# A change to a kernel

A Trainium2 kernel in Tile for eight cores. Each change is traced through the code before it is run; then its result is given, and at the end why.

## The inputs

From the reference program:

~~~python
D_MODEL = 1024
BATCH = 1
SEQ = 256
DEPTH = 2
HEAD_DIM = 64
MLA_HEADS = 4
MLA_Q_LORA = 256
MLA_KV_LORA = 128
MLA_NOPE = 64
MLA_ROPE = 32
MLA_V = 64
DIL_HEADS = 6
DIL_PATTERNS = ((128, 1), (512, 4), (2048, 16))
NSA_HEADS = 6
NSA_KV_GROUPS = 2
NSA_CMP_BLOCK = 32
NSA_CMP_STRIDE = 16
NSA_CMP_HIDDEN = 256
NSA_SEL_BLOCK = 64
NSA_TOP_N = 16
NSA_WINDOW = 512
Q_BLOCK = 128
MIX_WIDTH = (MLA_HEADS + DIL_HEADS + NSA_HEADS) * HEAD_DIM
D_FF = ((8 * D_MODEL // 3 + 255) // 256) * 256
ROPE_THETA = 10000.0
LN_EPS = 1e-5
RMS_EPS = 1e-6
NEG_INF = -1e30
FORCE_SCORE = 1e4
IN_SPLITS = (
    MLA_Q_LORA, MLA_KV_LORA, MLA_ROPE,
    DIL_HEADS * HEAD_DIM, DIL_HEADS * HEAD_DIM, DIL_HEADS * HEAD_DIM,
    NSA_HEADS * HEAD_DIM,
) + (NSA_KV_GROUPS * HEAD_DIM,) * 6 + (NSA_HEADS * 3,)
IN_WIDTH = sum(IN_SPLITS)
kernel_name = 'hybrid_mla_dilated_nsa_macaron_deepnorm'
_drawn_inputs = setup_float32
def setup_float32(seed: int = 0) -> dict:
    key = jax.random.key(0)
    k = jax.random.split(key, 14)
    beta = (8 * DEPTH) ** -0.25
    def nrm(kk, shape, scale):
        return jax.random.normal(kk, shape, jnp.float32) * scale
    return {
        'x': nrm(k[0], (BATCH, SEQ, D_MODEL), 1.0),
        'ffn_w_in': nrm(k[1], (DEPTH, 2, D_MODEL, 2 * D_FF), D_MODEL ** -0.5),
        'ffn_w_out': nrm(k[2], (DEPTH, 2, D_FF, D_MODEL), beta * D_FF ** -0.5),
        'ln_gain': 1.0 + nrm(k[3], (DEPTH, 3, D_MODEL), 0.02),
        'ln_bias': nrm(k[4], (DEPTH, 3, D_MODEL), 0.02),
        'w_in': nrm(k[5], (DEPTH, D_MODEL, IN_WIDTH), D_MODEL ** -0.5),
        'w_out': nrm(k[6], (DEPTH, MIX_WIDTH, D_MODEL), beta * MIX_WIDTH ** -0.5),
        'mla_q_norm': 1.0 + nrm(k[7], (DEPTH, MLA_Q_LORA), 0.02),
        'mla_kv_norm': 1.0 + nrm(k[8], (DEPTH, MLA_KV_LORA), 0.02),
        'mla_w_uq': nrm(k[9], (DEPTH, MLA_Q_LORA, MLA_HEADS * (MLA_NOPE + MLA_ROPE)), MLA_Q_LORA ** -0.5),
        'mla_w_ukv': nrm(k[10], (DEPTH, MLA_KV_LORA, MLA_HEADS * (MLA_NOPE + MLA_V)), MLA_KV_LORA ** -0.5),
        'nsa_cmp_pos': nrm(k[11], (DEPTH, 2, NSA_CMP_BLOCK, HEAD_DIM), 0.1),
        'nsa_cmp_w1': nrm(k[12], (DEPTH, 2, NSA_CMP_BLOCK * HEAD_DIM, NSA_CMP_HIDDEN),
                          (NSA_CMP_BLOCK * HEAD_DIM) ** -0.5),
        'nsa_cmp_w2': nrm(k[13], (DEPTH, 2, NSA_CMP_HIDDEN, HEAD_DIM), NSA_CMP_HIDDEN ** -0.5),
    }
def setup_float32(seed=0):
    import zlib
    import numpy as np
    out = dict(_drawn_inputs(seed))
    spreads = {}
    factors = {'mla_q_norm': 8.0, 'mla_kv_norm': 8.0, 'nsa_cmp_pos': 7.023}
    for name, (base, spread) in spreads.items():
        noise = np.random.default_rng([zlib.crc32(name.encode()), seed]).standard_normal(out[name].shape)
        drawn = base * np.exp(spread * noise) if base else spread * noise
        out[name] = __import__('jax').numpy.asarray(drawn.astype(out[name].dtype))
    for name, factor in factors.items():
        out[name] = (out[name] * factor).astype(out[name].dtype)
    return out
def setup_inputs():
    return {k: jnp.asarray(v).astype(jnp.bfloat16) for k, v in setup_float32(0).items()}
~~~

## The kernel

This version passes the check below. Parts that the changes do not touch are left out, as marked.

~~~python
import numpy as np
import ml_dtypes
import concourse.bass as bass
from concourse import mybir
BF = mybir.dt.bfloat16
F32 = mybir.dt.float32
H = mybir.dt.float16
ACT = mybir.ActivationFunctionType
OP = mybir.AluOpType
AX = mybir.AxisListType
ENG = mybir.EngineType
NC = 8
S = 256
D = 1024
T = 32
U = 16
# ... lines 17 to 29 left out
def _const_tables():
    r64 = np.zeros((128, 128), np.float32)
# ... lines 32 to 43 left out
    sel = np.zeros((128, 128), np.float32)
# ... lines 45 to 47 left out
    rr = np.zeros((128, 128), np.float32)
# ... lines 49 to 88 left out
def kernel(tc, ins, outs):
# ... lines 90 to 98 left out
    ):
        _body(tc, ins, outs, wp, fwp, ap_, one, pk, pp, pw)
def _body(tc, ins, outs, wp, fwp, ap_, one, pk, pp, pw):
    nc = tc.nc
    mm = nc.tensor.matmul
# ... lines 104 to 112 left out
    def after(later, earlier):
        tc.add_manual_dep(
            later.ins,
            earlier.ins.name,
            mybir.DependencyInfo(mybir.DependencyClass.Sync, mybir.DependencyReason.DATA),
            reason="bulk load behind an exchange",
        )
    def ps(dt=F32, w=512):
        return pp.tile([128, w], dt, name="ps", tag="ps")
# ... lines 122 to 127 left out
    def load_ffn(l, f, first=False):
# ... lines 129 to 134 left out
        for h in range(n):
            for c in range(2):
                insts.append(
# ... lines 138 to 145 left out
        insts.append(dma(out=wo[:, 0:2, :], in_=so[0:256, :].rearrange("(k p) f -> p k f", p=128)))
        insts.append(dma(out=wo[:96, 2, :], in_=so[256:352, :]))
        return (wi, wo), insts
    W = {}
    G = {}
# ... lines 151 to 166 left out
    r64, r32, sel, rr = (ct[:, i, :] for i in range(4))
# ... lines 168 to 171 left out
    def load_attn(l):
# ... lines 173 to 175 left out
        def ld(nm, c0, c1, n=2):
            t = wp.tile([128, 8, c1 - c0], BF, name=nm)
            q = 8 // n
            for h in range(n):
                insts.append(
                    dma(
                        out=t[:, q * h : q * h + q, :],
                        in_=wl[h * q * 128 : (h + 1) * q * 128, c0:c1].rearrange("(k p) f -> p k f", p=128),
                    )
                )
# ... lines 186 to 194 stand in the diff
        insts.append(dma(out=a["uk"][:], in_=ins["mla_w_ukv"][l]))
        a["uq"] = wp.tile([128, 2, 384], BF, name="uq")
        insts.append(dma(out=a["uq"][:], in_=ins["mla_w_uq"][l].rearrange("(k p) f -> p k f", p=128)))
        a["w2"] = wp.tile([64, 2, 4, 64], BF, name="w2")
        for v in range(2):
            insts.append(dma(out=a["w2"][:, v, :, :], in_=ins["nsa_cmp_w2"][l, v].rearrange("(q p) f -> p q f", p=64)))
        a["wo"] = wp.tile([128, 8, D], BF, name="awo")
        for h in range(4):
            insts.append(
# ... lines 204 to 209 left out
    A0, G["a0"] = load_attn(0)
    W[0, 1], G["f01"] = load_ffn(0, 1)
    eps_ln = wp.tile([128, 1], F32, name="eps_ln")
    eps_rms = wp.tile([128, 1], F32, name="eps_rms")
    nc.gpsimd.memset(eps_ln[:], 1e-5)
    nc.gpsimd.memset(eps_rms[:], 1e-6)
# ... lines 216 to 218 left out
    o1024, o128, o256, zeros = (ones[:, i, :] for i in range(4))
# ... lines 220 to 222 left out
    nc.vector.tensor_scalar(qident[:], ident, 0.25, None, op0=OP.mult)
    xT = [ap_.tile([128, 8, 8, U], H, name=f"xT{h}") for h in range(2)]
    def x_chunk(kq):
        p_ = ps(BF, 1024)
# ... lines 227 to 235 left out
        nc.scalar.copy(xT[1][:, :, 2 * kq : 2 * kq + 2, :], src[:, 1])
# ... lines 237 to 239 left out
    def warm(n):
        for _ in range(n):
            mm(w_[:], lhsT=warm_t[:, 0:128], rhs=warm_t[:], start=True, stop=True, skip_group_check=True)
    warm(14)
    class Exchange:
# ... lines 245 to 253 left out
        def send(self, i, src, pattern="R p f -> S p R f", kind="repeat"):
            self.inc[i] = self.cc.remote_dma_broadcast_einops(
                self.dsts[i], src, remote_sem=self.cc.sems[i], **{kind: pattern}
            )
        def wait(self, i):
            self.cc.wait_inc(self.cc.sems[i], self.inc[i], acquire=[self.dsts[i]])
    def ffn(W_, xT, xo, l, j, mode, first=None, mid=None):
# ... lines 261 to 264 left out
        def f1(h, m, ks):
            if (h, m) not in f:
                if first:
                    b = f[1 - h, m][0] if (1 - h, m) in f else ps()
                    f[h, m] = (b, 256 * h)
                else:
                    f[h, m] = (ps(), 0)
            b, o = f[h, m]
            m0, n = MT[m]
            for off in (0, 1):
                for k in ks:
                    mm(
# ... lines 277 to 281 left out
                        skip_group_check=True,
                    )
        def silu(h, m):
# ... lines 285 to 292 left out
            ev = nc.vector.tensor_tensor(hid[h, m][:n, :], sg[:n, :], u, op=OP.mult)
# ... lines 294 to 296 left out
        def f2(h, ms):
            if h not in y:
                y[h] = [ps(), ps()]
            for c in range(8):
                for m in ms:
                    n = MT[m][1]
                    mm(
# ... lines 304 to 308 left out
                        skip_group_check=True,
# ... lines 310 to 323 left out
        if mode == "attn":
            xb = ap_.tile([128, 8, T], H, name="xba")
            xl = ap_.tile([128, 8, T], H, name="xl")
            hv = lambda t, h: t[:, :, h * U : (h + 1) * U]
        else:
            xb = ap_.tile([128, 2, 8, U], H, name="xb")
            xl = None
# ... lines 331 to 340 left out
        with Exchange(*views) as ex:
# ... lines 342 to 352 left out
            if first:
# ... lines 354 to 372 left out
                ex.wait(0)
                ex.wait(1)
                warm(2)
                z = ps()
                for h in range(2):
                    for i in range(8):
                        mm(z[:, h * 128 : h * 128 + 128], lhsT=qident[:], rhs=rcv[h][:, i, :], start=(i == 0), stop=(i == 7))
                v = lambda t: t[:].rearrange("p c (h t) -> p h c t", h=2)
                gen = ln_full(z, xo_box[0], v(xb), l, j, v(xl))
# ... lines 382 to 385 left out
            else:
# ... lines 387 to 394 left out
                ex.wait(0)
# ... lines 396 to 402 left out
                ex.wait(1)
# ... lines 404 to 420 left out
                if mode != "attn":
                    ex.wait(2)
# ... lines 423 to 428 left out
                if mode != "attn":
                    ex.wait(3)
# ... lines 431 to 434 left out
        return new, xb, xl, dst if mode == "gather" else None, [hid["ev"]] + fev
    lnev = []
    def ln_full(z, xo, xb, l, j, want_lo=None):
        def hct(ap):
            return ap.rearrange("p (h c t) -> p h c t", h=2, t=U)
        zf = ap_.tile([128, 256], F32, name="zf")
        zz = ap_.tile([128, 4, 8, U], BF, name="zz")
        nc.vector.scalar_tensor_tensor(
            zf[:], xo[:].rearrange("p h c t -> p (h c t)"), ALPHA, z[:, 0:256], op0=OP.mult, op1=OP.add
        )
        flat = zz[:].rearrange("p a c t -> p (a c t)")
        nc.scalar.activation(flat[:, 256:512], zf[:], ACT.Square)
        nc.vector.tensor_copy(flat[:, 0:256], zf[:])
        st = ps()
        for c in range(8):
            mm(
                st[:, 0 : 4 * U].rearrange("p (a t) -> p a t", t=U),
# ... lines 452 to 457 left out
        def bc(ap):
            return ap.rearrange("p (h t) -> p h t", t=U).unsqueeze(2).broadcast_to([128, 2, 8, U])
        msq = ap_.tile([128, T], F32, name="msq")
        var = ap_.tile([128, T], F32, name="var")
# ... lines 462 to 470 stand in the diff
        gb = gains[:, i : i + 8].unsqueeze(1).unsqueeze(3).broadcast_to([128, 2, 8, U])
        bb = gains[:, 48 + i : 56 + i].unsqueeze(1).unsqueeze(3).broadcast_to([128, 2, 8, U])
        nc.vector.tensor_tensor(xc[:], xc[:], gb, op=OP.mult)
        nc.vector.tensor_tensor(xc[:], xc[:], bc(rstd[:]), op=OP.mult)
        lnev.append(nc.vector.tensor_tensor(xb, xc[:], bb, op=OP.add))
        yield
        xo_n = ap_.tile([128, 2, 8, U], F32, name="xo")
        nc.vector.tensor_tensor(xo_n[:], xc[:], bb, op=OP.add)
        if want_lo is not None:
            nc.vector.tensor_tensor(want_lo, xo_n[:], xb, op=OP.subtract)
        yield xo_n
    def ln_stages(z, xo, xo_n, xb, h, l, j, want_lo=None):
        zf = ap_.tile([128, 8, U], F32, name=f"zf{h}")
        zz = ap_.tile([128, 8, 2, U], BF, name=f"zz{h}")
        nc.vector.scalar_tensor_tensor(zf[:], xo[:, h], ALPHA, z(), op0=OP.mult, op1=OP.add)
        nc.scalar.activation(zz[:, :, 1, :], zf[:], ACT.Square)
        nc.vector.tensor_copy(zz[:, :, 0, :], zf[:])
        yield
        st = ps()
        for c in range(8):
            mm(
                st[:, 0 : 2 * U].rearrange("p (a t) -> p a t", t=U),
# ... lines 493 to 495 left out
                stop=(c == 7),
            )
        msq = ap_.tile([128, U], F32, name=f"msq{h}")
        var = ap_.tile([128, U], F32, name=f"var{h}")
# ... lines 500 to 508 stand in the diff
        gb = gains[:, i : i + 8].unsqueeze(2).broadcast_to([128, 8, U])
        bb = gains[:, 48 + i : 56 + i].unsqueeze(2).broadcast_to([128, 8, U])
        nc.vector.tensor_tensor(xc[:], xc[:], gb, op=OP.mult)
        yield
        nc.vector.tensor_tensor(xc[:], xc[:], rstd[:].unsqueeze(1).broadcast_to([128, 8, U]), op=OP.mult)
        lnev.append(nc.vector.tensor_tensor(xb, xc[:], bb, op=OP.add))
        yield
        nc.vector.tensor_tensor(xo_n[:, h], xc[:], bb, op=OP.add)
        if want_lo is not None:
            nc.vector.tensor_tensor(want_lo, xo_n[:, h], xb, op=OP.subtract)
        yield
    def ln_mid(z, xo, l, j):
        xb = ap_.tile([128, 2, 8, U], H, name="xb")
        dst = [ap_.tile([128, 8, 8, U], H, name=f"xT{h}") for h in range(2)]
        with Exchange(*[t[:].rearrange("p r c t -> p r (c t)") for t in dst]) as ex:
# ... lines 524 to 526 left out
            for h in range(2):
                ex.send(h, xb[:, h].rearrange("p c t -> p (c t)"))
# ... lines 529 to 531 left out
            ex.wait(0)
            ex.wait(1)
        return xo, dst
    def finish_out(xb, h):
        on = wp.tile([U, D], BF, name=f"on{h}", tag="wE" if h else "wD")
        for q in range(2):
            op_ = ps(H, 1024)
            for c in range(4):
                nc.tensor.transpose(op_[:U, c * 128 : (c + 1) * 128], xb[:, h, 4 * q + c, :], identh[:])
            (nc.scalar.copy if q else nc.vector.tensor_copy)(on[:, 512 * q : 512 * q + 512], op_[:U, 0:512])
        return on
    def proj(dst, wt, c0, x_, n=128):
        for k in range(8):
            mm(dst, lhsT=wt[:, k, c0 : c0 + n], rhs=x_[:, k, :], start=(k == 0), stop=(k == 7), skip_group_check=True)
    def proj2(dst, wt, c0, xs, n=128):
        for k in range(8):
            for i, x_ in enumerate(xs):
                mm(
                    dst,
                    lhsT=wt[:, k, c0 : c0 + n],
                    rhs=x_[:, k, :],
                    start=(k == 0 and i == 0),
                    stop=(k == 7 and i == 1),
                    skip_group_check=True,
                )
    def attention(l, a, xb, xl, evs):
        wA, wB, wC, wD, wE = (a[n] for n in ("wA", "wB", "wC", "wD", "wE"))
        def sl(b, i, n=1):
            return b[:, i * T : (i + n) * T]
        def s2(ap):
            return ap
        TB = one.tile([128, 8, T], H, name="TB")
        KB = one.tile([128, 5, 8, T], H, name="KB")
        VB = one.tile([128, 5, 8, T], H, name="VB")
        LB = one.tile([128, 4, 8, T], H, name="LB")
        CB = one.tile([64, 8, 32], H, name="CB")
        with Exchange(TB[:], KB[:], VB[:], LB[:], CB[:]) as ex:
            return attention_body(l, a, xb, xl, evs, wA, wB, wC, wD, wE, sl, s2, TB, KB, VB, LB, CB, ex)
    def attention_body(l, a, xb, xl, evs, wA, wB, wC, wD, wE, sl, s2, TB, KB, VB, LB, CB, ex):
        cst = {}
        kb_ = ps()
        proj(s2(sl(kb_, 3)), wC, 256, xb)
        proj(s2(sl(kb_, 4)), wC, 512, xb)
        for i in range(3):
            proj(s2(sl(kb_, i)), wB, i * 128, xb)
        n = 5 * T
        kbs = pk.tile([128, 7 * T], H, name="kbs")
        nc.scalar.copy(kbs[:, :n], kb_[:, :n])
# ... lines 580 to 594 stand in the diff
        nc.scalar.copy(g3[:], b1[:, 0 : 5 * T])
        ex.send(2, g3[:].rearrange("p (c t) -> p c t", t=T), "R p c t -> S p c R t")
        qb = ps()
        for i in range(3):
            proj(s2(sl(qb, 1 + i)), wD, i * 128, xb)
        for i in range(3):
            for k in range(8):
                for g in range(2):
                    mm(
                        s2(qb[64 * g : 64 * g + 64, (4 + i) * T : (5 + i) * T]),
# ... lines 605 to 608 left out
                        tile_position=(0, 64 * g),
                        skip_group_check=True,
                    )
        qraw = pk.tile([128, 7 * T], H, name="qraw")
        qr = pk.tile([128, 7 * T], H, name="qr")
        qt1 = pk.tile([128, 7 * T], F32, name="t1")
        qt2 = pk.tile([128, 7 * T], F32, name="t2")
# ... lines 616 to 689 stand in the diff
            for v in range(5):
                nc.tensor.transpose(
                    tp[:, v * 128 : (v + 1) * 128],
                    VB[:, v, 4 * h : 4 * h + 4, :].rearrange("p r t -> p (r t)"),
                    identh[:],
                )
# ... lines 696 to 716 stand in the diff
        kl = pk.tile([128, T], H, name="kl")
        qnh = pk.tile([128, 2, T], H, name="qnh")
        qnl = pk.tile([128, 2, T], H, name="qnl")
        qpl = pk.tile([128, T], H, name="qpl")
        uq = a["uq"]
        def q_latent():
# ... lines 723 to 738 stand in the diff
                for j, c_ in enumerate((cqh, cql)):
                    for h in range(4):
                        mm(
                            mq[32 * h : 32 * h + 32, 0:T],
                            lhsT=uq[:, k, h * 96 + 64 : h * 96 + 96],
# ... lines 744 to 746 left out
                            tile_position=(0, 32 * h),
                            skip_group_check=True,
                        )
            for i in range(2):
                for k in range(2):
                    for j, c_ in enumerate((cqh, cql)):
                        for e in range(2):
                            mm(
                                mq[64 * e : 64 * e + 64, (2 + i) * T : (3 + i) * T],
                                lhsT=uq[:, k, (2 * i + e) * 96 : (2 * i + e) * 96 + 64],
                                rhs=c_[:, k, :],
                                start=(k + j == 0),
                                stop=(k + j == 2),
# ... lines 760 to 770 stand in the diff
            mq = cst["mq"]
            nc.vector.tensor_tensor(kl[:], mq[:, 0:T], qraw[:, 0:T], op=OP.subtract)
            nc.vector.tensor_tensor(
                qnl[:], mq[:, 2 * T : 4 * T].rearrange("p (i t) -> p i t", t=T), qnh[:], op=OP.subtract
            )
            nc.vector.tensor_tensor(qt1[:, 0:T], mq[:, 0:T], cosT[:, 0:T], op=OP.mult)
        def q_rot2():
            mq = cst["mq"]
            mm(mq[:, T : 2 * T], lhsT=r32, rhs=qraw[:, 0:T], start=True, stop=False, skip_group_check=True)
            mm(mq[:, T : 2 * T], lhsT=r32, rhs=kl[:], start=False, stop=True, skip_group_check=True)
        def q_tail():
            mq = cst["mq"]
            nc.vector.tensor_tensor(qt2[:, 0:T], mq[:, T : 2 * T], sinT[:, 0:T], op=OP.mult)
            nc.vector.tensor_tensor(qt1[:, 0:T], qt1[:, 0:T], qt2[:, 0:T], op=OP.add)
            nc.vector.tensor_copy(qr[:, 0:T], qt1[:, 0:T])
            nc.vector.tensor_tensor(qpl[:], qt1[:, 0:T], qr[:, 0:T], op=OP.subtract)
# ... lines 787 to 790 left out
        def compress():
            cps = cst["cps"] = ps()
            for j in range(16):
                mm(cps[0:64, 32:33], lhsT=a["w1"][:, j, :], rhs=posT[:, l, j : j + 1], start=(j == 0), stop=(j == 15), skip_group_check=True)
            for j in range(16):
                mm(
                    cps[0:64, 0:30].rearrange("p (g w) -> p g w", g=2),
                    lhsT=a["w1"][:, j, :],
                    rhs=T2[:, :, 2 * j : 2 * j + 16 * 14 + 1 : 16],
                    start=(j == 0),
                    stop=(j == 15),
                    skip_group_check=True,
                )
        def compress2():
            cps = cst["cps"]
            posb = pk.tile([64, 1], F32, name="posb")
            nc.vector.tensor_copy(posb[:], cps[0:64, 32:33])
            nc.vector.tensor_scalar(hz[:], cps[0:64, 0:30], posb[:], None, op0=OP.add)
            nc.vector.tensor_scalar(ht[:], hz[:], -1.0, 80.0, op0=OP.mult, op1=OP.min)
            nc.scalar.activation(ht[:], ht[:], ACT.Exp)
        def compress_tail():
            nc.vector.tensor_scalar(ht[:], ht[:], 1.0, None, op0=OP.add)
            nc.vector.reciprocal(ht[:], ht[:])
            evs.append(nc.vector.tensor_tensor(hsl[:, 0:30], ht[:], hz[:], op=OP.mult))
            ex.send(4, hsl[:])
        KNh = one.tile([128, 2, S], H, name="KNh")
        KNl = one.tile([128, 2, S], H, name="KNl")
# ... lines 818 to 823 stand in the diff
                    for e in range(2):
                        mm(
                            kp[64 * e : 64 * e + 64, i * S : (i + 1) * S].rearrange("p (r t) -> p r t", t=T),
                            lhsT=uk[:, (2 * i + e) * 128 : (2 * i + e) * 128 + 64],
# ... lines 828 to 830 left out
                            tile_position=(0, 64 * e),
                            skip_group_check=True,
                        )
            cst["kp"] = kp
        def mla_kh():
            kp = cst["kp"]
            for i in range(2):
                nc.scalar.copy(KNh[:, i, :], kp[:, i * S : (i + 1) * S])
        def mla_kl():
            for i in range(2):
                nc.vector.tensor_tensor(KNl[:, i, :], cst["kp"][:, i * S : (i + 1) * S], KNh[:, i, :], op=OP.subtract)
        def mla_v():
            vp = ps()
            for h in range(2):
                for j in range(2):
                    mm(
                        vp[:, h * S : (h + 1) * S].rearrange("p (a b) -> p a b", a=4),
# ... lines 848 to 851 left out
                        skip_group_check=True,
                    )
            cst["vp"] = vp
        def mla_vc():
            vp = cst["vp"]
            nc.scalar.copy(Vmh[:, 0, :], vp[:, 0:S])
            nc.vector.tensor_copy(Vmh[:, 1, :], vp[:, S : 2 * S])
        cst["kc"] = pk.tile([128, 32], H, name="kc")
        nc.gpsimd.memset(cst["kc"][:], 0.0)
        def cmp_kv():
            ex.wait(4)
            kcp = cst["kcp"] = ps()
            for q in range(4):
                for g in range(2):
                    mm(
# ... lines 867 to 871 left out
                        tile_position=(0, 64 * g),
                        skip_group_check=True,
                    )
            for g in range(2):
                for q in range(4):
                    mm(
# ... lines 878 to 882 left out
                        skip_group_check=True,
                    )
        def cmp_kv2():
            kcp = cst["kcp"]
            kc = cst["kc"]
            for g in range(2):
                nc.vector.tensor_scalar(
# ... lines 890 to 893 left out
                    op0=OP.mult,
                )
            vc = pk.tile([16, 2, 64], H, name="vc")
            nc.vector.tensor_copy(vc[:15], kcp[0:15, 64:192].rearrange("p (g d) -> p g d", g=2))
# ... lines 898 to 904 stand in the diff
                stop=False,
                tile_position=(0, 64 * (oh % 2)),
                skip_group_check=True,
            )
        def v3(sp, r0, rn):
            return sp[r0 : r0 + rn, 0:S].rearrange("p (r t) -> p r t", t=T)
        def mask_mm(sp, rows_, m, kk, w=S):
            mm(sp[:rows_, 0:w], lhsT=sel[:kk, :rows_], rhs=m[:kk, :], start=True, stop=False, skip_group_check=True)
        def make(rows_, scores, gcol, vsrc):
            d = {}
            def s_():
                d["sp"] = ps()
                scores(d["sp"])
            def m_():
                d["mx"] = pk.tile([128, 1], F32, name="mx")
                nc.vector.tensor_reduce(d["mx"][:rows_, :], d["sp"][:rows_, 0:S], axis=AX.X, op=OP.max, negate=True)
            def x_():
                d["E"] = pk.tile([128, S], H, name="E")
                d["ll"] = pk.tile([128, 1], F32, name="ll")
                nc.scalar.activation(
                    d["E"][:rows_, :],
                    d["sp"][:rows_, 0:S],
                    ACT.Exp,
                    bias=d["mx"][:rows_, :],
                    accum_out=d["ll"][:rows_, :],
                )
            def r_():
                nc.vector.reciprocal(d["ll"][:rows_, :], d["ll"][:rows_, :])
            def g_():
                d["dg"] = pk.tile([128, 128], H, name="dg")
                if gcol is None:
                    nc.gpsimd.tensor_scalar(
                        d["dg"][:rows_, :rows_], identh[:rows_, :rows_], d["ll"][:rows_, :], None, op0=OP.mult
                    )
                else:
                    nc.gpsimd.tensor_scalar(
# ... lines 941 to 943 left out
                        gate[:rows_, gcol : gcol + 1],
                        op0=OP.mult,
                        op1=OP.mult,
                    )
            def t_():
                d["tp"] = ps()
                for h in range(2):
                    mm(
# ... lines 952 to 956 left out
                        skip_group_check=True,
                    )
            def c_():
                d["PT"] = pk.tile([128, 2, 128], H, name="PT")
                nc.scalar.copy(d["PT"][:, :, :rows_], d["tp"][:, 0:256].rearrange("p (h r) -> p h r", h=2)[:, :, :rows_])
            def v_():
                for h in range(2):
                    for i, (vfn, oh) in enumerate(vsrc):
                        pv(oh, vfn(h), d["PT"][:, h, i * 32 : (i + 1) * 32])
            return dict(S=s_, M=m_, X=x_, R=r_, G=g_, T=t_, C=c_, V=v_)
        packs = []
        for h0, hn in ((0, 4), (4, 2)):
            def sc(sp, h0=h0, hn=hn):
                mask_mm(sp, 32 * hn, mdil, 128)
                for i in range(hn):
# ... lines 972 to 974 left out
                    mm(
                        v3(sp, 32 * i, 32),
                        lhsT=qr[p0 : p0 + 64, s * T : (s + 1) * T],
# ... lines 978 to 980 left out
                        tile_position=(p0, 32 * i),
                        skip_group_check=True,
                    )
            packs.append(
# ... lines 985 to 994 left out
        for br, ks, vs in ((1, 3, 3), (2, 4, 4)):
            for g in range(2):
                def sc(sp, g=g, ks=ks):
                    mask_mm(sp, 96, mcaus, 128)
                    mm(
# ... lines 1000 to 1004 left out
                        skip_group_check=True,
# ... lines 1006 to 1017 left out
        def cmp_pack():
            d = {}
            def s_():
                d["sp"] = ps()
                mask_mm(d["sp"], 96, mcmp, 32, 32)
                mm(
                    d["sp"][0:96, 0:32],
                    lhsT=qraw[:, 4 * T : 7 * T],
                    rhs=cst["kc"][:],
                    start=False,
                    stop=True,
                    skip_group_check=True,
                )
            def m_():
# ... lines 1032 to 1035 left out
                nc.vector.tensor_tensor(
                    d["E"][:], spv, d["mx"][:].unsqueeze(2).broadcast_to([96, 2, 15]), op=OP.subtract
                )
            def x_():
                nc.scalar.activation(d["E"][:], d["E"][:], ACT.Exp)
            def r_():
                ll = pk.tile([96, 2], F32, name="cll")
                nc.vector.tensor_tensor(
                    d["E"][:], d["E"][:], cmp01[:96].unsqueeze(1).broadcast_to([96, 2, 15]), op=OP.mult
                )
                nc.vector.tensor_reduce(ll[:], d["E"][:], axis=AX.X, op=OP.add)
                nc.vector.tensor_scalar(ll[:], ll[:], 1e-30, None, op0=OP.max)
                nc.vector.reciprocal(ll[:], ll[:])
                d["ll"] = ll
            def g_():
                ll = d["ll"]
                nc.vector.tensor_tensor(ll[:], ll[:], gate[:, 0:6:3], op=OP.mult)
                d["P"] = pk.tile([96, 2, 16], H, name="cP")
                nc.vector.tensor_tensor(
                    d["P"][:, :, 0:15], d["E"][:], ll[:].unsqueeze(2).broadcast_to([96, 2, 15]), op=OP.mult
                )
            def t_():
                d["tp"] = ps(H, 1024)
# ... lines 1059 to 1063 left out
            def v_():
                for g in range(2):
                    for j in range(3):
                        pv(10 + 3 * g + j, cst["vc"][:15, g, :], d["PT"][:15, g * 96 + j * 32 : g * 96 + j * 32 + 32])
            return dict(S=s_, M=m_, X=x_, R=r_, G=g_, T=t_, C=c_, V=v_)
        packs.append(cmp_pack())
        def sc(sp):
            mask_mm(sp, 128, mcaus, 128)
            for q_, k_ in ((qnh, KNh), (qnl, KNh), (qnh, KNl)):
                for h in range(4):
                    p0 = 64 * (h % 2)
                    mm(
                        sp[32 * h : 32 * h + 32, 0:S],
# ... lines 1077 to 1080 left out
                        tile_position=(p0, 32 * h),
                        skip_group_check=True,
                    )
            for n, (q_, ks) in enumerate(((qr, 2), (qpl, 2), (qr, 3))):
                for h in range(4):
                    mm(
                        v3(sp, 32 * h, 32),
                        lhsT=q_[32 * h : 32 * h + 32, 0:T],
                        rhs=LB[32 * h : 32 * h + 32, ks],
                        start=False,
                        stop=(n == 2 and h == 3),
                        tile_position=(32 * h, 32 * h),
# ... lines 1093 to 1111 stand in the diff
            yp = cst["yp"]
            for k in ks:
                for c in range(8):
                    mm(
                        yp[:, 0:256].rearrange("p (h c t) -> p c h t", h=2, t=U)[:, c],
                        lhsT=a["wo"][:, k, c * 128 : (c + 1) * 128],
                        rhs=ob[:, k, :],
                        start=(first and k == ks[0] and c == 0),
                        stop=(last and k == ks[-1]),
                        skip_group_check=True,
# ... lines 1122 to 1128 stand in the diff
            at(s - 3, "R")
            at(s - 3, "G")
            at(s - 1, "M")
            at(s - 4, "T")
            if s <= n:
# ... lines 1134 to 1136 left out
            for f_ in hooks.get(s, ()):
# ... lines 1138 to 1143 left out
        return cst["yp"]
    gains = wp.tile([128, 102], F32, name="gains")
    posT = wp.tile([128, 2, 16], BF, name="posT")
    cosT = wp.tile([128, 6 * T], F32, name="cosT")
    sinT = wp.tile([128, 6 * T], F32, name="sinT")
    cosQ = wp.tile([128, 7 * T], F32, name="cosQ")
    sinQ = wp.tile([128, 7 * T], F32, name="sinQ")
    def setup():
        p_ = ps(BF, 1024)
        nc.tensor.transpose(p_[:, 0:102], rows[:], ident[:102, :102])
        nc.tensor.transpose(p_[:, 128:160], posr[:], ident[:32, :32])
        nc.vector.tensor_copy(gains[:], p_[:, 0:102])
        nc.vector.tensor_scalar(gains[:, 96:100], gains[:, 96:100], 96.0 ** -0.5, None, op0=OP.mult)
        nc.vector.tensor_copy(posT[:], p_[:, 128:160].rearrange("p (l j) -> p l j", l=2))
        for dst, dq, off in ((cosT, cosQ, 0), (sinT, sinQ, 2 * T)):
            nc.gpsimd.tensor_copy(dst[:, 0:T], ftab[:, off : off + T])
            src = ftab[:, off + T : off + 2 * T].unsqueeze(1)
            nc.gpsimd.tensor_copy(
                dst[:, T : 6 * T].rearrange("p (s t) -> p s t", t=T), src.broadcast_to([128, 5, T])
            )
            nc.gpsimd.tensor_scalar(
                dq[:, T : 7 * T].rearrange("p (s t) -> p s t", t=T), src.broadcast_to([128, 6, T]), 0.125, None, op0=OP.mult
            )
    xo_box = []
    def own_x():
        p_ = ps(BF, 1024)
# ... lines 1170 to 1173 left out
        xo_box.append(t)
    a0 = G["a0"]
    def mid():
        own_x()
        setup()
    xo, xb, xl, _, ev = ffn(W[0, 0], xT, None, 0, 0, "attn", x_chunk, mid)
    after(a0[4], ev[0])
    after(a0[6], ev[2])
# ... lines 1182 to 1188 stand in the diff
    xo, xT = ln_mid(zfn, xo, 0, 1)
    after(a1[0], lnev[-1])
    n0 = len(lnev)
    xo, _, _, xT, ev = ffn(W[0, 1], xT, xo, 0, 2, "gather")
    after(a1[4], ev[1])
    after(a1[6], ev[2])
    after(a1[8], lnev[n0 + 1])
    W[1, 1], f11 = load_ffn(1, 1)
    xo, xb, xl, _, ev = ffn(W[1, 0], xT, xo, 1, 0, "attn")
    after(a1[13], ev[1])
    after(a1[14], ev[2])
    evs = []
    zfn = attention(1, A1, xb, xl, evs)
    after(a1[19], evs[1])
    after(a1[21], evs[2])
    xo, xT = ln_mid(zfn, xo, 1, 1)
    ffn(W[1, 1], xT, xo, 1, 2, "out")
~~~

## The check

Each version is built for the chip and then run in the instruction-level simulator with its race detector on. The run must end, and the outputs must be finite and agree with the reference within bounds. A version can fail by a data race, a semaphore race, a deadlock, NaN or inf, wrong values, a read of memory that it has not written, or a refusal by the build. The simulator fills memory that was never written with NaN and refuses most reads of bytes that still belong to an earlier tile. Tile gives a tile its slot at its first write; tiles of one tag take their slots in the order in which the code first writes them, while other ready work may be reordered; a deadlock over slots is found when the kernel is built. The race detector takes semaphore waits and drains, with what follows from them, as order. Queue order serves between TensorE's matmuls and transposes, except in the row-tile case below; on another engine it does not order a compute instruction's write after an earlier compute instruction's read, whatever the distance. It also counts as data races, when nothing orders them, two engines on one PSUM bank and 32-partition quadrant, reads included; two matmuls from different row tiles of one tiling mode into one bank and quadrant; and two Pool instructions in which different Q7 cores both read or both write the same 16 partitions, the cores being counted from each operand's start partition. A wait on an engine's compute instruction covers its earlier compute instructions. Most reads of SBUF or PSUM bytes last written under another tensor's name are refused, padding included.

## Change 1, to the kernel above

~~~diff
--- before.py
+++ after.py
@@ -186,9 +186,9 @@
             a[nm] = t
         ld("wC", 1952, 2738, 4)
         ld("wB", 800, 1568, 4)
-        ld("wA", 0, 416)
         ld("wD", 416, 800)
         ld("wE", 1568, 1952)
+        ld("wA", 0, 416)
         a["w1"] = wp.tile([128, 16, 64], BF, name="w1")
         insts.append(dma(out=a["w1"][:], in_=ins["nsa_cmp_w1"][l, 0].rearrange("(j p) f -> p j f", p=128)))
         a["uk"] = wp.tile([128, 512], BF, name="uk")
@@ -462,9 +462,9 @@
         rstd = ap_.tile([128, T], F32, name="rstd")
         xc = ap_.tile([128, 2, 8, U], F32, name="xc")
         nc.scalar.activation(msq[:], st[:, 0:T], ACT.Square)
-        nc.vector.tensor_tensor(xc[:], hct(zf[:]), bc(st[:, 0:T]), op=OP.subtract)
         nc.vector.scalar_tensor_tensor(var[:], msq[:], -1.0, st[:, T : 2 * T], op0=OP.mult, op1=OP.add)
         nc.vector.tensor_scalar(var[:], var[:], 0.0, None, op0=OP.max)
+        nc.vector.tensor_tensor(xc[:], hct(zf[:]), bc(st[:, 0:T]), op=OP.subtract)
         nc.scalar.activation(var[:], var[:], ACT.Ln, bias=eps_ln[:])
         nc.scalar.activation(rstd[:], var[:], ACT.Exp, scale=-0.5)
         i = (l * 3 + j) * 8
@@ -500,9 +500,9 @@
         rstd = ap_.tile([128, U], F32, name=f"rstd{h}")
         nc.scalar.activation(msq[:], st[:, 0:U], ACT.Square)
         xc = ap_.tile([128, 8, U], F32, name=f"xc{h}")
-        nc.vector.tensor_tensor(xc[:], zf[:], st[:, 0:U].unsqueeze(1).broadcast_to([128, 8, U]), op=OP.subtract)
         nc.vector.scalar_tensor_tensor(var[:], msq[:], -1.0, st[:, U : 2 * U], op0=OP.mult, op1=OP.add)
         nc.vector.tensor_scalar(var[:], var[:], 0.0, None, op0=OP.max)
+        nc.vector.tensor_tensor(xc[:], zf[:], st[:, 0:U].unsqueeze(1).broadcast_to([128, 8, U]), op=OP.subtract)
         nc.scalar.activation(var[:], var[:], ACT.Ln, bias=eps_ln[:])
         nc.scalar.activation(rstd[:], var[:], ACT.Exp, scale=-0.5)
         i = (l * 3 + j) * 8
@@ -580,15 +580,24 @@
         t1 = pk.tile([128, 7 * T], F32, name="t1")
         t2 = pk.tile([128, 7 * T], F32, name="t2")
         nc.vector.tensor_tensor(t1[:, :n], kb_[:, :n], cosT[:, T : 6 * T], op=OP.mult)
-        b1 = ps()
-        proj(s2(sl(b1, 3)), wC, 384, xb)
-        proj(s2(sl(b1, 4)), wC, 640, xb)
+        b0 = ps()
+        proj(s2(sl(b0, 0)), wC, 0, xb)
+        proj(s2(sl(b0, 1)), wC, 128, xb)
         rp = ps()
         mm(rp[:, :n], lhsT=r64, rhs=kbs[:, :n], start=True, stop=True, skip_group_check=True)
+        g0 = one.tile([128, 8, T], H, name="g0")
+        nc.scalar.copy(
+            g0[:].rearrange("p (q v) t -> p v q t", v=2),
+            b0[:, 0 : 2 * T].rearrange("p (v t) -> p v t", v=2).unsqueeze(2).broadcast_to([128, 2, 4, T]),
+        )
         g1 = one.tile([128, 5 * T], H, name="g1")
         nc.vector.tensor_tensor(t2[:, :n], rp[:, :n], sinT[:, T : 6 * T], op=OP.mult)
         evs.append(nc.vector.tensor_tensor(g1[:], t1[:, :n], t2[:, :n], op=OP.add))
         ex.send(1, g1[:].rearrange("p (c t) -> p c t", t=T), "R p c t -> S p c R t")
+        ex.send(0, g0[:], "R p S f -> S p R f", "rearrange")
+        b1 = ps()
+        proj(s2(sl(b1, 3)), wC, 384, xb)
+        proj(s2(sl(b1, 4)), wC, 640, xb)
         for i in range(3):
             proj(s2(sl(b1, i)), wB, 384 + i * 128, xb)
         g3 = one.tile([128, 5 * T], H, name="g3")
@@ -616,74 +625,91 @@
         qrp = ps()
         nc.scalar.copy(qraw[:, T : 7 * T], qb[:, T : 7 * T])
         nc.vector.tensor_tensor(qt1[:, T : 7 * T], qb[:, T : 7 * T], cosQ[:, T : 7 * T], op=OP.mult)
-        lat = ps()
-        proj2(s2(sl(lat, 0)), wA, 256, (xb, xl))
-        kr = ps()
-        proj2(s2(kr[0:32, 0:T]), wA, 384, (xb, xl), 32)
+        mm(qrp[:, T : 7 * T], lhsT=r64, rhs=qraw[:, T : 7 * T], start=True, stop=True, skip_group_check=True)
+        nc.vector.tensor_tensor(qt2[:, T : 7 * T], qrp[:, T : 7 * T], sinQ[:, T : 7 * T], op=OP.mult)
+        nc.vector.tensor_tensor(qr[:, T : 7 * T], qt1[:, T : 7 * T], qt2[:, T : 7 * T], op=OP.add)
+        ex.wait(1)
         sq = pk.tile([128, 3 * T], H, name="sq")
-        nc.scalar.activation(sq[:, 0:T], lat[:, 0:T], ACT.Square)
         kph = pk.tile([32, 2, T], H, name="kph")
-        nc.vector.tensor_copy(kph[:, 0, :], kr[0:32, 0:T])
-        nc.vector.tensor_tensor(kph[:, 1, :], kr[0:32, 0:T], kph[:, 0, :], op=OP.subtract)
-        b0 = ps()
-        proj(s2(sl(b0, 0)), wC, 0, xb)
-        proj(s2(sl(b0, 1)), wC, 128, xb)
-        g0 = one.tile([128, 8, T], H, name="g0")
-        nc.scalar.copy(
-            g0[:].rearrange("p (q v) t -> p v q t", v=2),
-            b0[:, 0 : 2 * T].rearrange("p (v t) -> p v t", v=2).unsqueeze(2).broadcast_to([128, 2, 4, T]),
-        )
-        ex.send(0, g0[:], "R p S f -> S p R f", "rearrange")
-        mm(lat[:, T : 2 * T], lhsT=o128, rhs=sq[:, 0:T], start=True, stop=True, skip_group_check=True)
-        for i in range(2):
-            mm(kr[:, T : 2 * T], lhsT=sel[0:32, :], rhs=kph[:, i, :], start=(i == 0), stop=(i == 1), skip_group_check=True)
-        for i in range(2):
-            mm(kr[:, 2 * T : 3 * T], lhsT=rr[0:32, :], rhs=kph[:, i, :], start=(i == 0), stop=(i == 1), skip_group_check=True)
         rs = pk.tile([128, 2 * T], F32, name="rs")
-        nc.scalar.activation(rs[:, 0:T], lat[:, T : 2 * T], ACT.Ln, bias=eps_rms[:])
-        nc.scalar.activation(rs[:, 0:T], rs[:, 0:T], ACT.Exp, scale=-0.5)
         g2 = one.tile([128, 4 * T], H, name="g2")
         u1 = pk.tile([128, T], F32, name="u1")
         u2 = pk.tile([128, T], F32, name="u2")
         cn = pk.tile([128, 3, T], F32, name="cn")
-        nc.vector.tensor_tensor(u1[:], kr[:, T : 2 * T], cosT[:, 0:T], op=OP.mult)
-        nc.vector.tensor_tensor(u2[:], kr[:, 2 * T : 3 * T], sinT[:, 0:T], op=OP.mult)
-        nc.vector.scalar_tensor_tensor(
-            cn[:, 0, :], lat[:, 0:T], gains[:, 100 + l : 101 + l], rs[:, 0:T], op0=OP.mult, op1=OP.mult
-        )
-        nc.vector.tensor_tensor(u1[:], u1[:], u2[:], op=OP.add)
-        nc.vector.tensor_copy(g2[:, 0:T], cn[:, 0, :])
-        nc.vector.tensor_copy(g2[:, 2 * T : 3 * T], u1[:])
-        nc.vector.tensor_tensor(g2[:, T : 2 * T], cn[:, 0, :], g2[:, 0:T], op=OP.subtract)
-        evs.append(nc.vector.tensor_tensor(g2[:, 3 * T : 4 * T], u1[:], g2[:, 2 * T : 3 * T], op=OP.subtract))
-        ex.wait(1)
-        ex.send(3, g2[:].rearrange("p (c t) -> p c t", t=T), "R p c t -> S p c R t")
-        ex.wait(2)
-        ex.wait(0)
-        ex.wait(3)
-        mm(qrp[:, T : 7 * T], lhsT=r64, rhs=qraw[:, T : 7 * T], start=True, stop=True, skip_group_check=True)
-        nc.vector.tensor_tensor(qt2[:, T : 7 * T], qrp[:, T : 7 * T], sinQ[:, T : 7 * T], op=OP.mult)
-        nc.vector.tensor_tensor(qr[:, T : 7 * T], qt1[:, T : 7 * T], qt2[:, T : 7 * T], op=OP.add)
-        latq = ps()
-        for k in range(8):
-            for j in range(3):
+        def lat_kr():
+            lat = cst["lat"] = ps()
+            proj2(s2(sl(lat, 0)), wA, 256, (xb, xl))
+            kr = cst["kr"] = ps()
+            proj2(s2(kr[0:32, 0:T]), wA, 384, (xb, xl), 32)
+            nc.scalar.activation(sq[:, 0:T], lat[:, 0:T], ACT.Square)
+            nc.vector.tensor_copy(kph[:, 0, :], kr[0:32, 0:T])
+            nc.vector.tensor_tensor(kph[:, 1, :], kr[0:32, 0:T], kph[:, 0, :], op=OP.subtract)
+        def lat_mid():
+            lat, kr = cst["lat"], cst["kr"]
+            mm(lat[:, T : 2 * T], lhsT=o128, rhs=sq[:, 0:T], start=True, stop=True, skip_group_check=True)
+            for j, r_ in ((1, sel), (2, rr)):
+                for i in range(2):
+                    mm(
+                        kr[:, j * T : (j + 1) * T],
+                        lhsT=r_[0:32, :],
+                        rhs=kph[:, i, :],
+                        start=(i == 0),
+                        stop=(i == 1),
+                        skip_group_check=True,
+                    )
+            nc.scalar.activation(rs[:, 0:T], lat[:, T : 2 * T], ACT.Ln, bias=eps_rms[:])
+            nc.scalar.activation(rs[:, 0:T], rs[:, 0:T], ACT.Exp, scale=-0.5)
+        def lat_tail():
+            lat, kr = cst["lat"], cst["kr"]
+            nc.vector.tensor_tensor(u1[:], kr[:, T : 2 * T], cosT[:, 0:T], op=OP.mult)
+            nc.vector.tensor_tensor(u2[:], kr[:, 2 * T : 3 * T], sinT[:, 0:T], op=OP.mult)
+            nc.vector.scalar_tensor_tensor(
+                cn[:, 0, :], lat[:, 0:T], gains[:, 100 + l : 101 + l], rs[:, 0:T], op0=OP.mult, op1=OP.mult
+            )
+            nc.vector.tensor_tensor(u1[:], u1[:], u2[:], op=OP.add)
+            nc.vector.tensor_copy(g2[:, 0:T], cn[:, 0, :])
+            nc.vector.tensor_copy(g2[:, 2 * T : 3 * T], u1[:])
+            nc.vector.tensor_tensor(g2[:, T : 2 * T], cn[:, 0, :], g2[:, 0:T], op=OP.subtract)
+            evs.append(nc.vector.tensor_tensor(g2[:, 3 * T : 4 * T], u1[:], g2[:, 2 * T : 3 * T], op=OP.subtract))
+            ex.send(3, g2[:].rearrange("p (c t) -> p c t", t=T), "R p c t -> S p c R t")
+        def gate_proj():
+            gp = cst["gp"] = ps()
+            for k in range(8):
+                for j in range(3):
+                    mm(
+                        gp[32 * j : 32 * j + 32, 0:6].rearrange("p (g b) -> p g b", g=2),
+                        lhsT=xb[:, k, :],
+                        rhs=wC[:, k, 768:786].rearrange("p (g j b) -> p j g b", g=2, j=3)[:, j],
+                        start=(k == 0),
+                        stop=(k == 7),
+                        tile_position=(0, 32 * j),
+                        skip_group_check=True,
+                    )
+        def qlat_proj():
+            latq = cst["latq"] = ps()
+            proj2(s2(sl(latq, 0)), wA, 0, (xb, xl))
+            proj2(s2(sl(latq, 1)), wA, 128, (xb, xl))
+            nc.scalar.activation(sq[:, T : 3 * T], latq[:, 0 : 2 * T], ACT.Square)
+        def qlat_mid():
+            latq = cst["latq"]
+            for i in range(2):
                 mm(
-                    latq[32 * j : 32 * j + 32, 4 * T : 4 * T + 6].rearrange("p (g b) -> p g b", g=2),
-                    lhsT=xb[:, k, :],
-                    rhs=wC[:, k, 768:786].rearrange("p (g j b) -> p j g b", g=2, j=3)[:, j],
-                    start=(k == 0),
-                    stop=(k == 7),
-                    tile_position=(0, 32 * j),
+                    latq[:, 2 * T : 3 * T],
+                    lhsT=o256,
+                    rhs=sq[:, (1 + i) * T : (2 + i) * T],
+                    start=(i == 0),
+                    stop=(i == 1),
                     skip_group_check=True,
                 )
-        proj2(s2(sl(latq, 0)), wA, 0, (xb, xl))
-        proj2(s2(sl(latq, 1)), wA, 128, (xb, xl))
-        nc.scalar.activation(sq[:, T : 3 * T], latq[:, 0 : 2 * T], ACT.Square)
+            nc.scalar.activation(rs[:, T : 2 * T], latq[:, 2 * T : 3 * T], ACT.Ln, bias=eps_rms[:])
+            nc.scalar.activation(rs[:, T : 2 * T], rs[:, T : 2 * T], ACT.Exp, scale=-0.5)
         T2 = one.tile([128, 2, S], H, name="T2")
-        for g in range(2):
-            tb = TB[64 * g : 64 * g + 64].rearrange("p r t -> p (r t)")
-            nc.vector.tensor_copy(T2[0:64, g, :], tb)
-            nc.scalar.copy(T2[64:128, g, 0 : S - 1], tb[:, 1:S])
+        def raw2():
+            ex.wait(0)
+            for g in range(2):
+                tb = TB[64 * g : 64 * g + 64].rearrange("p r t -> p (r t)")
+                nc.vector.tensor_copy(T2[0:64, g, :], tb)
+                nc.gpsimd.tensor_copy(T2[64:128, g, 0 : S - 1], tb[:, 1:S])
         Vn = one.tile([128, 2, 5, 128], H, name="Vn")
         def vnat(h):
             tp = ps(H, 1024)
@@ -696,21 +722,21 @@
             src = tp[:, 0:640].rearrange("p (v d) -> p v d", v=5)
             nc.scalar.copy(Vn[:, h, 0:3, :], src[:, 0:3])
             nc.vector.tensor_copy(Vn[:, h, 3:5, :], src[:, 3:5])
-        vnat(0)
-        for i in range(2):
+        def vnat0():
+            ex.wait(2)
+            vnat(0)
+        def vnat1():
+            vnat(1)
+        def zero_o():
+            cst["oT"] = ps()
             mm(
-                latq[:, 2 * T : 3 * T],
-                lhsT=o256,
-                rhs=sq[:, (1 + i) * T : (2 + i) * T],
-                start=(i == 0),
-                stop=(i == 1),
+                cst["oT"][:, 0 : 8 * T],
+                lhsT=zeros,
+                rhs=xb[:].rearrange("p c t -> p (c t)"),
+                start=True,
+                stop=False,
                 skip_group_check=True,
             )
-        nc.scalar.activation(rs[:, T : 2 * T], latq[:, 2 * T : 3 * T], ACT.Ln, bias=eps_rms[:])
-        nc.scalar.activation(rs[:, T : 2 * T], rs[:, T : 2 * T], ACT.Exp, scale=-0.5)
-        vnat(1)
-        oT = ps()
-        mm(oT[:, 0 : 8 * T], lhsT=zeros, rhs=xb[:].rearrange("p c t -> p (c t)"), start=True, stop=False, skip_group_check=True)
         cqh = pk.tile([128, 2, T], H, name="cqh")
         cql = pk.tile([128, 2, T], H, name="cql")
         gate = pk.tile([96, 6], F32, name="gate")
@@ -723,16 +749,14 @@
             for i in range(2):
                 nc.vector.scalar_tensor_tensor(
                     cn[:, 1 + i, :],
-                    latq[:, i * T : (1 + i) * T],
+                    cst["latq"][:, i * T : (1 + i) * T],
                     gains[:, 96 + 2 * l + i : 97 + 2 * l + i],
                     rs[:, T : 2 * T],
                     op0=OP.mult,
                     op1=OP.mult,
                 )
-            nc.vector.tensor_scalar(gate[:], latq[:96, 4 * T : 4 * T + 6], -1.0, 80.0, op0=OP.mult, op1=OP.min)
             nc.vector.tensor_copy(cqh[:], cn[:, 1:3, :])
             nc.vector.tensor_tensor(cql[:], cn[:, 1:3, :], cqh[:], op=OP.subtract)
-            nc.scalar.activation(gate[:], gate[:], ACT.Exp)
         def q_up():
             mq = cst["mq"] = ps()
             for k in range(2):
@@ -760,11 +784,14 @@
                                 tile_position=(0, 64 * e),
                                 skip_group_check=True,
                             )
+        def gate_exp():
+            nc.vector.tensor_scalar(gate[:], cst["gp"][:96, 0:6], -1.0, 80.0, op0=OP.mult, op1=OP.min)
+            nc.scalar.activation(gate[:], gate[:], ACT.Exp)
         def gates():
             nc.vector.tensor_scalar(gate[:], gate[:], 1.0, None, op0=OP.add)
+            nc.vector.reciprocal(gate[:], gate[:])
         def q_copy():
             mq = cst["mq"]
-            nc.vector.reciprocal(gate[:], gate[:])
             nc.scalar.copy(qraw[:, 0:T], mq[:, 0:T])
             nc.scalar.copy(qnh[:], mq[:, 2 * T : 4 * T].rearrange("p (i t) -> p i t", t=T))
         def q_rot():
@@ -818,6 +845,7 @@
         Vmh = one.tile([128, 2, S], H, name="Vmh")
         uk = a["uk"]
         def mla_k():
+            ex.wait(3)
             kp = ps()
             for i in range(2):
                 for j in range(2):
@@ -898,7 +926,7 @@
             cst["vc"] = vc
         def pv(oh, lhsT, rhs, start=False):
             mm(
-                oT[64 * (oh % 2) : 64 * (oh % 2) + 64, (oh // 2) * T : (oh // 2 + 1) * T],
+                cst["oT"][64 * (oh % 2) : 64 * (oh % 2) + 64, (oh // 2) * T : (oh // 2 + 1) * T],
                 lhsT=lhsT,
                 rhs=rhs,
                 start=False,
@@ -1093,19 +1121,38 @@
                         skip_group_check=True,
                     )
         packs.append(make(128, sc, None, [((lambda a_, h=h: Vmh[:, a_, h * 64 : (h + 1) * 64]), h) for h in range(4)]))
-        hooks = {
-            0: (q_latent, compress),
-            1: (q_up, gates, compress2),
-            2: (compress_tail, q_copy, mla_k),
-            3: (q_rot, mla_kh, mla_v),
-            4: (q_rot2, mla_kl, cmp_kv, cmp_kv2),
-            5: (q_tail, mla_vc),
-        }
-        packs = [packs[i] for i in (0, 1, 2, 3, 4, 6, 7, 5)]
+        if l == 0:
+            hooks = {
+                0: (gate_proj,),
+                1: (raw2, vnat0, gate_exp),
+                2: (vnat1, gates),
+                3: (lat_kr,),
+                4: (lat_mid, qlat_proj),
+                5: (lat_tail, qlat_mid, compress, zero_o),
+                6: (compress2, q_latent),
+                7: (compress_tail, q_up),
+                8: (q_copy, mla_k, q_rot),
+                9: (mla_kh, q_rot2, mla_kl, q_tail, mla_v, cmp_kv),
+                10: (cmp_kv2, mla_vc),
+            }
+            order = (0, 1, 2, 3, 4, 5, None, None, None, None, 7, 6)
+        else:
+            hooks = {
+                0: (lat_kr, gate_proj),
+                1: (gate_exp, lat_mid, qlat_proj, raw2),
+                2: (lat_tail, gates, compress, qlat_mid),
+                3: (compress2, q_latent, vnat0),
+                4: (compress_tail, q_up, vnat1),
+                5: (q_copy, mla_k, q_rot, zero_o),
+                6: (mla_kh, q_rot2, mla_kl, q_tail, mla_v),
+                7: (cmp_kv, cmp_kv2, mla_vc),
+            }
+            order = (0, 1, 2, 3, 4, 5, None, 7, 6)
+        packs = [None if i is None else packs[i] for i in order]
         n = len(packs)
         ob = one.tile([128, 8, T], H, name="ob")
         def wout(k0, k1):
-            (nc.vector.tensor_copy)(ob[:, k0:k1, :], oT[:, k0 * T : k1 * T].rearrange("p (k t) -> p k t", t=T))
+            (nc.vector.tensor_copy)(ob[:, k0:k1, :], cst["oT"][:, k0 * T : k1 * T].rearrange("p (k t) -> p k t", t=T))
         def wmm(ks, first, last):
             if first:
                 cst["yp"] = ps()
@@ -1122,7 +1169,7 @@
                     )
         for s in range(n + 6):
             def at(i, st_):
-                if 0 <= i < n:
+                if 0 <= i < n and packs[i]:
                     packs[i][st_]()
             at(s, "S")
             at(s - 6, "V")
@@ -1182,7 +1229,7 @@
     W[1, 0], f10 = load_ffn(1, 0)
     evs = []
     zfn = attention(0, A0, xb, xl, evs)
-    after(a0[14], evs[0])
+    after(a0[12], evs[0])
     after(a0[19], evs[1])
     after(a0[21], evs[2])
     A1, a1 = load_attn(1)
~~~

### Trace

1. The hunks in order.
 - `load_attn`: `wA` moves behind `wD` and `wE` in `insts`.
 - Both LN hunks: the `xc` subtract moves behind the `var` operations.
 - Attention head: `b0`, `g0` and send 0 move ahead of `b1`; send 1 still precedes send 0.
 - Big hunk: the latent and gate code becomes hooks. `gate_proj` gets its own PSUM tile `gp`. The lower T2 copy moves from `nc.scalar.copy` to `nc.gpsimd.tensor_copy`.
 - vnat and zero hunk: `vnat0`, `vnat1` and `zero_o`; `oT` lives in `cst`.
 - Gate hunks: `gate_exp` is split out, and the reciprocal moves into `gates`.
 - `mla_k` gains `ex.wait(3)`; `pv` and `wout` read `cst["oT"]`.
 - Hooks and order: per layer, with None entries; `at` skips None.
 - The tail: `after(a0[12], evs[0])` in place of 14.

2. Load indices. wC is 0-3, wB 4-7, wD 8-9, wE 10-11, wA 12-13, w1 14, uk 15, uq 16, w2 17-18, wo 19-22. Can holding `a0[12]` behind `evs[0]` form a circle? `evs[0]` is the g1 add, fed by `kb_` (wC, wB), r64 and the tables, none at index 12 or above. `evs[1]` (lat_tail) needs wA at 12-13, ahead of 19. `evs[2]` (compress_tail) needs w1 at 14, ahead of 21. No circle.

3. LN. `xc` reads zf and st; `var` reads msq and st. Neither writes what the other reads, and the ACT Ln still follows the clamp. Values are unchanged.

4. Exchange. Layer 0 order: sends 1, 0, 2; wait 1; wait 0 (hook 1); wait 2 (hook 1); send 3 (hook 5); send 4 (hook 7); wait 3 (hook 8); wait 4 (hook 9). Layer 1: wait 0 at 1, send 3 at 2, wait 2 at 3, send 4 at 4, wait 3 at 5, wait 4 at 7. Every wait follows its own send in the same program on eight cores, and no send needs a later wait: send 4 needs T2, hence wait 0, which is earlier. KB is read from S0 after wait 1, VB in vnat after wait 2, LB in mla_k, mla_v and the MLA scores after wait 3. Closed, as far as the left-out class goes.

5. Hooks by hand, layer 0. Order length is 12: MLA at position 10, cmp at 11. Pack 0 reaches V at s=6; `zero_o` ran at hook 5, vnat at 1 and 2. NSA pack 2 reaches G at s=5; gate is finished at hook 2. MLA S at s=10 needs KNh, KNl, qnh, qnl, qr and qpl, all finished by hook 9. cmp S at s=11 follows cmp_kv2 at 10. Last V is at s=17, the last trip of range(18). Layer 1: n=9, MLA at 7 after hook 6, cmp at 8 after hook 7, last V at 14 of range(15). MLA remains second last, so left-out lines keyed to n keep their distance from it.

6. PSUM slots. The positions of X and C are left out; taking s-2 and s-5, layer 1 at s=5 touches sp3, sp4, sp5, tp0, tp1, mq, kp and oT: eight over the whole trip. Does a new tile wait on itself? sp3 ends with X3 and tp0 with C0; neither consumes kp or oT, so ready work can free them. No cycle shows. In `gp`, three M=32 groups lie in quadrants 0, 1 and 2, each with its own start at k=0; quadrants are independent for `first_mm` by the Trainium skill's PSUM page. `gate_exp` reads partitions 0-95, exactly those written.

7. T2 contents. The Pool copy writes columns 0 to 254 of partitions 64-127. The largest compress index is 30+224=254, so column 255 is never read. SBUF to SBUF, fp16 both ends: legal memory for Pool.

8. Pool neighbours. `nc.gpsimd.tensor_copy(T2[64:128, g, 0 : S - 1], tb[:, 1:S])` starts its output at partition 64. Counted from the operand's start, core 0 writes 64-79, core 1 80-95, core 2 96-111, core 3 112-127. For g=1 the input also starts at 64, so core 0 reads 64-79. Does the g=0/g=1 pair clash? Input of g=0 is 0-63 and of g=1 64-127, disjoint; both outputs use the same core for the same sixteen. That pair is clean.

9. The other Pool work starts at partition 0. `nc.gpsimd.memset(cst["kc"][:], 0.0)` covers 128 partitions: core 4 writes 64-79. `g_` for a 128-row pack does `nc.gpsimd.tensor_scalar(d["dg"][:rows_, :rows_], identh...)`: core 4 reads and writes 64-79. So core 0 in the T2 copies and core 4 in these touch the same sixteen partitions, which the stated check counts even for two reads. The Trainium skill's GPSIMD page says consecutive Pool instructions are no barrier between Q7 cores: a core starts the next as soon as its share ends.

10. Does a wait order them? Layer 0: the copies are in hook 1 and G0 is at s=3. G0 needs `ll` from R0 (Vector), from X0 (Scalar), from M0 and S0. S0 reads qr, KB and mdil; none waits on T2. dg is pack 0's first, with no earlier holder in the layer. T2's first consumer is `compress` in hook 5, later than G0, so its wait cannot order the copies before G0. On the other side, kc's first printed use is in cmp_kv2, so nothing printed waits on the memset before the copies; their gate is TB's arrival. T2, dg, kc and identh share no bytes, so byte overlap gives no wait between them. The earlier ACT copy had no Q7 cores, so the moved engine brings this pairing in. The engine used by `ex.wait` and `ex.send` is left out; a sequencer wait there would not by itself mean that Pool's cores have finished.

11. Weighing. Loads, semaphores, slots, hook order, gates and T2 bounds close. What stays open is the partition-shifted Pool copy beside unshifted Pool instructions with no printed wait between, in both directions. It does not depend on the data, and layer 0 meets it first. The doubt is whether the builder or the left-out Exchange lines add an order. The forecast is a data race.

Verdict before the run: it fails with a data race (chance of passing: 40 in 100).

### Result

The version passed the check.

## Why change 1 passed

A near version read memory that it had not written, or went out of bounds:

~~~text
concourse.bass_interp.WorkerFailure: Worker process crashed during simulation: 1 (exit code 1), 2 (exit code 1), 3 (exit code 1), 4 (exit code 1), 5 (exit code 1), 6 (exit code 1), 7 (exit code 1), 8 (exit code 1)
Worker 1 raised RuntimeError: Attempt to read data for sbuf tensor gate_766 (id: 102) accessed memory that's uninitialized
(The other workers' errors are in this exception's `raised`, and on stderr.)
~~~

From that version to this one (the hunks that bear on the fault; 2 others are left out):

~~~diff
--- before.py
+++ after.py
@@ -756,8 +756,6 @@
                     op1=OP.mult,
                 )
-            nc.vector.tensor_scalar(gate[:], cst["latq"][:96, 4 * T : 4 * T + 6], -1.0, 80.0, op0=OP.mult, op1=OP.min)
             nc.vector.tensor_copy(cqh[:], cn[:, 1:3, :])
             nc.vector.tensor_tensor(cql[:], cn[:, 1:3, :], cqh[:], op=OP.subtract)
-            nc.scalar.activation(gate[:], gate[:], ACT.Exp)
         def q_up():
             mq = cst["mq"] = ps()
@@ -787,9 +785,12 @@
                                 skip_group_check=True,
                             )
+        def gate_exp():
+            nc.vector.tensor_scalar(gate[:], cst["gp"][:96, 0:6], -1.0, 80.0, op0=OP.mult, op1=OP.min)
+            nc.scalar.activation(gate[:], gate[:], ACT.Exp)
         def gates():
             nc.vector.tensor_scalar(gate[:], gate[:], 1.0, None, op0=OP.add)
+            nc.vector.reciprocal(gate[:], gate[:])
         def q_copy():
             mq = cst["mq"]
-            nc.vector.reciprocal(gate[:], gate[:])
             nc.scalar.copy(qraw[:, 0:T], mq[:, 0:T])
             nc.scalar.copy(qnh[:], mq[:, 2 * T : 4 * T].rearrange("p (i t) -> p i t", t=T))
@@ -1124,11 +1125,11 @@
             hooks = {
                 0: (gate_proj,),
-                1: (raw2, vnat0),
-                2: (vnat1,),
+                1: (raw2, vnat0, gate_exp),
+                2: (vnat1, gates),
                 3: (lat_kr,),
                 4: (lat_mid, qlat_proj),
                 5: (lat_tail, qlat_mid, compress, zero_o),
                 6: (compress2, q_latent),
-                7: (compress_tail, q_up, gates),
+                7: (compress_tail, q_up),
                 8: (q_copy, mla_k, q_rot),
                 9: (mla_kh, q_rot2, mla_kl, q_tail, mla_v, cmp_kv),
@@ -1139,8 +1140,8 @@
             hooks = {
                 0: (lat_kr, gate_proj),
-                1: (lat_mid, qlat_proj, raw2),
-                2: (lat_tail, compress, qlat_mid),
+                1: (gate_exp, lat_mid, qlat_proj, raw2),
+                2: (lat_tail, gates, compress, qlat_mid),
                 3: (compress2, q_latent, vnat0),
-                4: (compress_tail, q_up, gates, vnat1),
+                4: (compress_tail, q_up, vnat1),
                 5: (q_copy, mla_k, q_rot, zero_o),
                 6: (mla_kh, q_rot2, mla_kl, q_tail, mla_v),
~~~

The riskiest place is the timing of `gate` in layer 0. The loop calls `at(s - 3, "G")` ahead of `for f_ in hooks.get(s, ()):`. Pack 2, the first of the `((1, 3, 3), (2, 4, 4))` packs, therefore reaches `g_` at s=5 and reads `gate[:rows_, gcol : gcol + 1]` on Pool.

In the near version the first write of `gate` stood in `q_latent`, which is hook 6. The reciprocal was later still, in `q_copy`, which is hook 8. The read at s=5 came first in the code, and the run stopped on `gate_766`, "accessed memory that's uninitialized". The message does not name the reader; pack 2's `g_` is likely.

The passing version writes `gate` in `gate_exp` at hook 1 and finishes it in `gates` at hook 2, now with the reciprocal. That is three trips before s=5. In layer 1 the old table put `gates` at 4 and the reciprocal at 5, behind that trip's G, so pack 2 would have read 1+exp instead of its inverse (not run). The new table has 1 and 2.

The deciding rule, that Tile by itself draws a read's dependency only to a write that the code has already issued, rests on the printed loop and the message.

The trace in hindsight. The forecast rested on steps 9 and 10. Step 9 took the check's "the same 16 partitions" as it is written, which asks for no common bytes, so only an order could clear the pair. Step 10 took "none waits on T2" as a sign that there was no order. The check adds that a wait on an engine's compute instruction covers its earlier compute instructions, so direct consumers of `T2` were too few to look at. What closed the pair is not settled by the run; the simulator's pass says nothing about Q7 cores on a chip.

Step 10 also supposed an engine for `ex.wait`, which is false: `wait_inc` as called here executes nothing itself; this core's later accesses to the acquired buffer wait for the arrivals.

Step 5 did close the real risk with "gate is finished at hook 2", but step 11 gave it no rank. Step 6 guessed the places of X and C.

To carry over. When prologue work moves into hooks of a software pipeline, compare for each shared tile the trip of its last preparing write with the trip of its first reading stage, and note whether stages or hooks run first within a trip.
